# A change to a kernel

A Trainium2 kernel in Tile. Each change is traced through the code before it is run; then its result is given, and at the end why.

## The inputs

From the reference program:

~~~python
D_MODEL = 1024
BATCH = 1
SEQ = 512
DEPTH = 2
GRID_W = 64
CTX_LEN = 256
EPS = 1e-6
CONV_DIM = 512
CONV_K = 31
MLSTM_HEADS = 4
MLSTM_DIM = 1024
MLSTM_HEAD_DIM = MLSTM_DIM // MLSTM_HEADS
MLSTM_CHUNK = 64
M_INIT = -1e30
ATTN_HEADS = 8
ATTN_KV_HEADS = 2
ATTN_GROUP = ATTN_HEADS // ATTN_KV_HEADS
ATTN_HEAD_DIM = 64
ATTN_DIM = ATTN_HEADS * ATTN_HEAD_DIM
KV_DIM = ATTN_KV_HEADS * ATTN_HEAD_DIM
Q_BLOCK = 128
ROPE_THETA = 10000.0
D_FF = 2816
FFN_CONV_K = 3
N_BRANCH = 3
IN_SIZES = (2 * CONV_DIM, 3 * MLSTM_DIM, MLSTM_DIM, 4 * MLSTM_HEADS, ATTN_DIM, KV_DIM, KV_DIM, N_BRANCH * D_MODEL)
N_IN = sum(IN_SIZES)
kernel_name = "hybrid_conv_mlstm_gqa_prefix_dit_block"
_drawn_inputs = setup_inputs
def setup_inputs(seed: int = 0) -> dict:
    key = jax.random.key(seed)
    ks = jax.random.split(key, 32)
    f32 = jnp.float32
    D = D_MODEL
    L = DEPTH
    def nrm(i, shape, scale):
        return jax.random.normal(ks[i], shape, f32) * scale
    fb = jnp.linspace(3.0, 6.0, MLSTM_HEADS, dtype=f32)
    zh = jnp.zeros((MLSTM_HEADS,), f32)
    gate_base = jnp.concatenate([zh, fb, zh, fb])
    return {
        "x": nrm(0, (BATCH, SEQ, D), 1.0),
        "c": nrm(1, (BATCH, D), 1.0),
        "ctx": nrm(2, (BATCH, CTX_LEN, D), 1.0),
        "c_ctx": nrm(3, (D,), 1.0),
        "ada_w": nrm(4, (L, D, 6 * D), 0.5 * D ** -0.5),
        "ada_b": nrm(5, (L, 6 * D), 0.02),
        "norm1_w": 1.0 + nrm(6, (L, D), 0.02),
        "norm2_w": 1.0 + nrm(7, (L, D), 0.02),
        "w_in": nrm(8, (L, D, N_IN), D ** -0.5),
        "branch_gate_b": nrm(9, (L, N_BRANCH * D), 0.02),
        "conv_dw_w": nrm(10, (L, CONV_K, CONV_DIM), CONV_K ** -0.5),
        "conv_dw_b": nrm(11, (L, CONV_DIM), 0.02),
        "conv_ln_w": 1.0 + nrm(12, (L, CONV_DIM), 0.02),
        "conv_ln_b": nrm(13, (L, CONV_DIM), 0.02),
        "w_conv_out": nrm(14, (L, CONV_DIM, D), CONV_DIM ** -0.5),
        "mlstm_gate_b": gate_base + nrm(15, (L, 4 * MLSTM_HEADS), 0.1),
        "mlstm_norm_w": 1.0 + nrm(16, (L, MLSTM_DIM), 0.02),
        "w_mlstm_out": nrm(17, (L, MLSTM_DIM, D), MLSTM_DIM ** -0.5),
        "q_norm_w": 1.0 + nrm(18, (L, ATTN_HEAD_DIM), 0.02),
        "k_norm_w": 1.0 + nrm(19, (L, ATTN_HEAD_DIM), 0.02),
        "w_attn_out": nrm(20, (L, ATTN_DIM, D), ATTN_DIM ** -0.5),
        "w_out": nrm(21, (L, D, D), D ** -0.5),
        "ffn_w_up": nrm(22, (L, D, 2 * D_FF), D ** -0.5),
        "ffn_conv_w": nrm(23, (L, FFN_CONV_K, 2 * D_FF), FFN_CONV_K ** -0.5),
        "ffn_conv_b": nrm(24, (L, 2 * D_FF), 0.02),
        "ffn_w_down": nrm(25, (L, D_FF, D), D_FF ** -0.5),
    }
def setup_inputs(seed=0):
    import zlib
    import numpy as np
    out = dict(_drawn_inputs(seed))
    spreads = {}
    factors = {'norm1_w': 7.08,
     'norm2_w': 6.32,
     'branch_gate_b': 8.0,
     'conv_dw_b': 8.0,
     'conv_ln_w': 8.0,
     'conv_ln_b': 8.0,
     'mlstm_norm_w': 8.0,
     'q_norm_w': 8.0,
     'k_norm_w': 8.0,
     'ffn_conv_b': 6.809}
    for name, (base, spread) in spreads.items():
        noise = np.random.default_rng([zlib.crc32(name.encode()), seed]).standard_normal(out[name].shape)
        drawn = base * np.exp(spread * noise) if base else spread * noise
        out[name] = jnp.asarray(drawn.astype(out[name].dtype))
    for name, factor in factors.items():
        out[name] = (out[name] * factor).astype(out[name].dtype)
    return out
~~~

## The kernel

This version passes the check below. Parts that the changes do not touch are left out, as marked.

~~~python
from collections import deque
from contextlib import ExitStack
import numpy as np
import concourse.bass as bass
import concourse.tile as tile
from concourse import mybir
F32 = mybir.dt.float32
F32R = mybir.dt.float32r
AF = mybir.ActivationFunctionType
ALU = mybir.AluOpType
AX = mybir.AxisListType
PSUM = bass.MemoryType.PSUM
DRAM = bass.MemoryType.DRAM
D = 1024
KC = D // 128
L = 512
C = 256
T = L + C
DEPTH = 2
EPS = 1e-6
CONV = 512
TAPS = 31
HALF = TAPS // 2
NH = 4
HD = 256
AH = 8
DFF = 2816
NF = DFF // 128
GRID_W = 64
GP = HALF + L + HALF + C + HALF
CW = L + HALF + C
XO, CO = HALF, HALF + L + HALF
NEG = -1e30
O_CONV, O_Q, O_K, O_V, O_O = 0, 1024, 2048, 3072, 4096
O_G, O_AQ, O_AK, O_AV, O_BG = 5120, 5136, 5648, 5776, 5904
UNIT = 4
BLOCKS = (1400, 1368)
HEADS = [["c o0 o1 q v", "0:D1 2:S0 6:R0 9:S1 18:D2 22:V0 24:R1 26:S2 41:R2 44:V1 60:V2 60:D*"]] * 3 +     [["c o0 o1 b b x0", "0:D1 2:S0 6:R0 9:S1 18:D2 24:R1 26:S2 28:V0 40:R2 44:V1 52:s 56:V2"]]
HEADS1 = [["c o1 q v", "2:S0 4:D1 18:R0 25:S1 41:R1 42:V0 60:V1 60:D*"]] + [["c o0 o1 q v", "2:S0 4:D1 18:R0 25:S1 41:R1 42:V0 61:V1 61:D*"]] * 2 +     [["c o0 o1 b b x0", "2:S0 4:D1 15:R0 21:S1 35:R1 38:V0 51:V1 51:s"]]
# ... lines 40 to 50 stand in the diff
ENGINES = {mybir.EngineType.PE, mybir.EngineType.DVE, mybir.EngineType.Activation, mybir.EngineType.Pool,
           mybir.EngineType.SP}
def span(a, n=128):
    return tuple(range(a, a + n))
def ffn_order(opt):
    out, waiting, i = [], None, 0
    groups = opt["fgroups"]
    for g, n in enumerate(groups):
        for j in range(n):
            if g < len(groups) - 1 and j == min(opt["skew"], n - 1) and waiting:
                out.append(waiting)
                waiting = None
            out.append(("up", i + j, 1))
        if waiting:
            out.append(waiting)
        waiting = ("down", i, n)
        i += n
    return out + [waiting]
PARS = dict(n1=(0, 8), adab=(8, 48), n2=(56, 8), cb=(64, 4), gb=(68, 1), qw=(69, 1), kw=(70, 1), fw0=(71, 66), fb0=(137, 22),
            bg=(159, 24), cw=(183, 124), lnw=(307, 4), lnb=(311, 4), mnw=(315, 8), fw1=(323, 66), fb1=(389, 22))
NPAR, NPRE, NHALF = 411, 56, 159
def layout(inp):
    f = {k: np.asarray(v) for k, v in inp.items()}
    x, ctx = f["x"][0], f["ctx"][0]
    arr = {}
    arr["xt"] = np.ascontiguousarray(np.concatenate([x, ctx], 0).T.reshape(KC, 128, T))
    cc = np.zeros((128, KC, 2), np.float32)
    cc[:, :, 0] = f["c"][0].reshape(KC, 128).T
    cc[:, :, 1] = f["c_ctx"].reshape(KC, 128).T
    arr["cc"] = cc
    arr["aw"] = np.ascontiguousarray(
        f["ada_w"].reshape(DEPTH, KC, 128, 6, 1024).transpose(0, 3, 1, 2, 4))
    par = np.zeros((DEPTH, 128, NPAR), np.float32)
    def put(l, name, a):
        o, n = PARS[name]
        par[l, :, o:o + n] = a
    for l in range(DEPTH):
        cols = lambda v: v.reshape(-1, 128).T
        put(l, "n1", cols(f["norm1_w"][l]))
        put(l, "n2", cols(f["norm2_w"][l]))
        put(l, "adab", cols(f["ada_b"][l]))
        put(l, "bg", cols(f["branch_gate_b"][l]))
        put(l, "cw", f["conv_dw_w"][l].reshape(TAPS, 4, 128).transpose(2, 1, 0).reshape(128, 124))
        put(l, "cb", cols(f["conv_dw_b"][l]))
        put(l, "lnw", cols(f["conv_ln_w"][l]))
        put(l, "lnb", cols(f["conv_ln_b"][l]))
        g = f["mlstm_gate_b"][l]
        gb = np.zeros((128, 1), np.float32)
        for i, p in ((0, 0), (1, 64), (2, 32), (3, 96)):
            gb[p:p + 4, 0] = g[4 * i:4 * i + 4]
        put(l, "gb", gb)
        put(l, "mnw", cols(f["mlstm_norm_w"][l]))
        put(l, "qw", np.concatenate([f["q_norm_w"][l]] * 2)[:, None])
        put(l, "kw", np.concatenate([f["k_norm_w"][l]] * 2)[:, None])
        fw, fb = f["ffn_conv_w"][l].reshape(3, 2 * NF, 128).transpose(2, 1, 0), cols(f["ffn_conv_b"][l])
        for i in range(2):
            put(l, f"fw{i}", fw[:, i * NF:i * NF + NF].reshape(128, 66))
            put(l, f"fb{i}", fb[:, i * NF:i * NF + NF])
    arr["par"] = par
    i128 = np.eye(128, dtype=np.float32)
    bd = np.kron(np.eye(2), np.ones((64, 1))).astype(np.float32)
    t, s = np.meshgrid(np.arange(128), np.arange(128))
    mf = np.where(t >= s, 0.0, NEG).astype(np.float32)
    mb = np.where(t <= s, 0.0, NEG).astype(np.float32)
    sel = np.zeros((128, 8), np.float32)
    for g in range(4):
        for q in range(2):
            sel[32 * g + q, 2 * g + q] = 1
    selrow = np.zeros((128, 8), np.float32)
    for i in range(8):
        selrow[(i % 4) + 32 * (i // 4), i] = 1
    arr["cst"] = np.concatenate([i128, mf, mb, np.ones((128, 1), np.float32), bd, sel, selrow], 1)
    n_freq = 16
    inv = np.float32(10000.0) ** (-np.arange(n_freq, dtype=np.float32) / np.float32(n_freq))
    row = np.repeat(np.arange(L // GRID_W, dtype=np.float32), GRID_W)
    col = np.tile(np.arange(GRID_W, dtype=np.float32), L // GRID_W)
    ang = np.concatenate([row[:, None] * inv, col[:, None] * inv], 1).astype(np.float32)
    cos, sin = np.cos(ang).T, np.sin(ang).T
    arr["rope"] = np.stack([np.concatenate([cos] * 4, 0), np.concatenate([sin, -sin] * 2, 0)], 1).astype(np.float32)
    return arr
# ... lines 131 to 149 left out
RAW, PB, CB = 3, 4, 10
# ... lines 151 to 161 left out
                self.pool.tile([128, UNIT * 128], F32, tag="raw", bufs=RAW, name=f"raw{self.l}_{u}")
# ... lines 163 to 233 left out
def build(tc, A):
# ... lines 235 to 237 left out
    with ExitStack() as es:
# ... lines 239 to 241 left out
        wp = es.enter_context(tc.tile_pool(name="wp", bufs=3))
        tp = es.enter_context(tc.tile_pool(name="tp", bufs=1))
# ... lines 244 to 246 left out
        class Two:
            def __init__(self):
                self.tiles = mm(512), mm(512)
            def __getitem__(self, at):
                p_, c_ = at
# ... lines 252 to 267 left out
        def alloc(tag, bufs, w, dt=F32):
            return tp.tile([128, w], dt, tag=tag, name=nm(tag), bufs=bufs)
        def big():
            return xp.tile([128, T], F32, tag="big", name=nm("big"))
        def t3(w=T):
            return alloc("t3", 3, w)
        def sg2():
            return alloc("sig", 2, T)
        def tb(dt=F32, w=T):
            return alloc("B", 8, w, dt)
        def tcc(dt=F32, w=T):
            return alloc("C", CB, w, dt)
        def tac(w, dt=F32):
            return alloc("AC", 4, w, dt)
        def tgl(w, dt=F32):
            return alloc("G", 2, w, dt)
# ... lines 284 to 340 left out
        def ada(l, vecs):
# ... lines 342 to 348 left out
                load()
                yield
            for vec in vecs:
                acc = pv()
                for k in range(KC):
                    r = ahead.popleft()
                    for g in range(4):
                        pe.matmul(acc[32 * g:32 * g + 32, 0:256], cs[:, k, :], r[g // 2][:, g % 2 * 256:g % 2 * 256 + 256],
                                  start=(k == 0), stop=(k == KC - 1), tile_position=(0, 32 * g))
                    load()
                    yield
                yield from ada_end(l, vec, acc)
                yield
        def ada_end(l, vec, acc):
            rows = t3()[:, 0:256]
            copy(rows, acc[:, 0:256])
            yield
            tr = sm()
            for j in range(2):
                pe.matmul(tr[:, 8 * j:8 * j + 8], rows[:, 128 * j:128 * j + 128], sel, start=True, stop=True)
            dve.tensor_tensor(
                out=mods[l][:, vec * 8:vec * 8 + 8, :].rearrange("p (g j) s -> p g j s", g=4),
                in0=tr[:, 0:16].rearrange("p (j g s) -> p g j s", j=2, g=4),
                in1=par(l, "adab", vec * 8, 8).rearrange("p (g j o) -> p g j o", g=4, o=1).to_broadcast([128, 4, 2, 2]),
                op=ALU.add)
        def ada_first():
            room = [tb] * 8 + [tcc] * 8 + [lambda w: tac(w)] * 4 + [lambda w: alloc("P", PB, w)] * 4 + \
                   [lambda w: tgl(w)] * 2 + [lambda w: alloc("sig", 2, w)] * 2 + [lambda w: alloc("rb", 2, w)] * 2 + \
                   [lambda w, t=t: xp.tile([128, T], F32, tag=t, name=nm(t))[:, 0:w] for t in ("hh", "hl")]
            room = iter(room)
            parts = [(f, vec) for f in range(2) for vec in (1, 0)]
            loaded = []
            def load(f, vec):
                rs = []
                for k in range(KC):
                    rs.append(next(room)(w=512))
                    sp.dma_start(out=rs[k], in_=A["aw"][0, vec, k, :, 512 * f:512 * f + 512])
                loaded.append(rs)
            def product(f, vec, rs):
                acc, row = pv(), t3()[:, 0:512] if vec else alloc("den", 1, 512)
                for k in range(KC):
                    c_ = 32 * (k % 4)
                    pe.matmul(acc[c_:c_ + 32, :], cs[:, k, :], rs[k][:, 0:512], start=(k < 4), stop=(k >= 4), tile_position=(0, c_))
                copy(row, acc)
                return f, vec, row
            def end(f, vec, row):
                tr = sm()
                for g in range(4):
                    pe.matmul(tr[:, 2 * g:2 * g + 2], row[:, 128 * g:128 * g + 128], pick, start=True, stop=True)
                o = vec * 8 + 4 * f
                dve.tensor_tensor(out=mods[0][:, o:o + 4, :], in0=tr[:, 0:8].rearrange("p (g s) -> p g s", s=2),
                                  in1=par(0, "adab", o, 4).rearrange("p (g o) -> p g o", o=1).to_broadcast([128, 4, 2]),
                                  op=ALU.add)
            for p_ in parts[:3]:
                load(*p_)
            W.load(RAW)
            load(*parts[3])
            yield
            a = product(*parts[0], loaded[0])
            b = product(*parts[1], loaded[1])
            end(*a)
            end(*b)
            yield
            a = product(*parts[2], loaded[2])
            yield
            b = product(*parts[3], loaded[3])
            end(*a)
            yield
            end(*b)
            yield
        def ada_dve(l, vec, streams=2):
            accs = [[alloc("P", PB, 512) for _ in range(2)] for _ in range(streams)]
            order = [(k, j) for k in range(KC) for j in range(2)]
            ahead = ada_load(l, vec, *order[0])
            yield
            for i, (k, j) in enumerate(order):
                r_, ahead = ahead, ada_load(l, vec, *order[i + 1]) if i + 1 < len(order) else None
                for q in range(streams):
                    a_ = accs[q][j]
                    if k == 0:
                        dve.tensor_scalar(out=a_, in0=r_, scalar1=cs[:, k, q:q + 1], scalar2=None, op0=ALU.mult)
                    else:
                        dve.scalar_tensor_tensor(out=a_, in0=r_, scalar=cs[:, k, q:q + 1], in1=a_, op0=ALU.mult, op1=ALU.add)
                yield
            acc = pv()
            for q in range(streams):
                for g in range(4):
                    pe.matmul(acc[32 * g:32 * g + 32, 0:256], unit[:, 1 - q:33 - q],
                              accs[q][g // 2][:, (g % 2) * 256:(g % 2) * 256 + 256],
                              start=(q == 0), stop=(q == streams - 1), tile_position=(0, 32 * g))
            yield from ada_end(l, vec, acc)
            yield
        pending = []
        def background(n=1):
            for _ in range(n):
                while pending:
                    try:
                        next(pending[0])
                        break
                    except StopIteration:
                        pending.pop(0)
        def background_all():
            while pending:
                background()
        X, XC = (0, L, 0), (L, C, 1)
        XA, XB = (0, L // 2, 0), (L // 2, L // 2, 0)
        def ones_sum(src, a, n):
            ps = sm()
            for i, s_ in enumerate(src):
                pe.matmul(ps[:, 0:n], one.to_broadcast([128, 128]), s_[:, a:a + n], start=(i == 0),
                          stop=(i == len(src) - 1))
            return ps
        def spread(src, w, row=0):
            r = sm()
            for g in range(4):
                pe.matmul(r[:, g * w:g * w + w], ident[:, 32 * g + row:32 * g + row + 1].to_broadcast([128, 128]), src[:, 0:w],
                          start=True, stop=True)
            return r
        def send_rows(out, src, w, row=0):
            for g in range(4):
                (sp, act)[g % 2].dma_start(out=out[:, g * w:g * w + w],
                             in_=src[32 * g + row:32 * g + row + 1, 0:w].rearrange("p (o n) -> p o n", o=1).to_broadcast([1, 128, w]))
        def row_sums(srcs, a, w):
            ps = sm()
            for i, s_ in enumerate(srcs):
                for g in range(4):
                    pe.matmul(ps[32 * g:32 * g + 32, 0:w], one.to_broadcast([128, 32]), s_[:, a + g * w:a + g * w + w],
                              start=(i == 0), stop=(i == len(srcs) - 1), tile_position=(0, 32 * g))
            return ps
        def rsqrt(out, sums, scale):
            act.activation(out=out, in_=sums, func=AF.Sqrt, scale=scale, bias=eps)
            dve.reciprocal(out, out)
        def rstd(srcs, a, n, cnt):
            w = n // 4
            ps = row_sums(srcs, a, w)
            y = srcs[-1][:, a:a + w]
            rsqrt(y, ps[:, 0:w], 1.0 / cnt)
            return spread(y, w)
        def half_sums(src, a, n):
            w, sums = n // 2, sm()
            for g in range(4):
                b = a + (g % 2) * w
                pe.matmul(sums[32 * g:32 * g + 32, 0:w], hsel[g // 2].to_broadcast([128, 32]), src[:, b:b + w], start=True,
                          stop=True, tile_position=(0, 32 * g))
            rsqrt(src[:, a:a + w], sums[:, 0:w], 1.0 / 64)
        def half_spread(src, a, n):
            w, r = n // 2, sm()
            for c_ in range(2):
                for v_ in range(2):
                    g = 2 * v_ + c_
                    pe.matmul(r[64 * v_:64 * v_ + 64, c_ * w:c_ * w + w],
                              ident[:, 32 * g:32 * g + 1].to_broadcast([128, 64]), src[:, a:a + w], start=True, stop=True,
                              tile_position=(0, 64 * v_))
            return r[:, 0:n]
        class Norm:
            def __init__(self, l, nw, sc0, sh0, opt):
                self.opt = opt
                self.l, self.sc0, self.sh0, self.nw = l, sc0, sh0, nw
                self.acc = alloc("rs", 2, T)
                self.last = {}
                self.amul = None
                self.hs = []
            def square(self, k, x, seg):
                o, n, s = seg
                if k == 0:
                    act.activation(out=self.acc[:, o:o + n], in_=x[:, o:o + n], func=AF.Square)
# ... lines 515 to 517 left out
                if k < KC - 1:
                    dve.tensor_tensor(out=self.acc[:, o:o + n], in0=self.acc[:, o:o + n], in1=q[:, o:o + n], op=ALU.add)
                else:
                    self.last[seg] = q
            def scale_early(self, xs, every):
                ps, y, at = sm(), self.last[every][:, 0:T // 4], ((0, L // 4, 0), (L, C // 4, L // 4))
                for o, w, c_ in at:
                    for i, s_ in enumerate((self.acc, self.last[every])):
# ... lines 526 to 528 left out
                rsqrt(y, ps[:, 0:T // 4], 1.0 / D)
                r = mm(T)
                for o, w, c_ in at:
# ... lines 532 to 557 left out
            def block_parts(self, y, seg, k):
# ... lines 559 to 561 left out
                lo_part(hl[:, o:o + n], y, hh[:, o:o + n], dve if k in self.opt["dve_lo"] else pool)
# ... lines 563 to 569 left out
            def apply(self, xs, seg, n, each):
                self.parts()
                o, w = seg[0], seg[1] // 4
                ps = row_sums([self.acc, self.last[seg]], o, w)
                y = self.last[seg][:, o:o + w]
                rsqrt(y, ps[:, 0:w], 1.0 / D)
# ... lines 576 to 614 left out
        norm = Norm(0, "n1", 8, 0, OPT[0])
        more = lambda u: alloc("P", PB, UNIT * 128)
        room = lambda: tac(UNIT * 128, F32R)
        W = Weights(nc, A["ws"], 0, wp, more, room)
        first = ada_first()
        next(first)
# ... lines 621 to 624 left out
        for f in range(2):
            next(first)
            norm.factors(4 * f, 4)
            for k in range(4 * f, 4 * f + 4):
                for seg in (X, XC):
                    norm.apply_scaled(xs, seg, [k])
                if k == 1:
                    next(first)
                elif k == 2:
                    next(first)
# ... lines 635 to 637 left out
        for l in range(DEPTH):
            opt = OPT[l]
            on = lambda name: dict(a=act, d=dve, p=pool)[opt[name]]
# ... lines 641 to 680 left out
            def mgates(gp):
# ... lines 682 to 698 left out
                rm = sg2()
# ... lines 700 to 746 left out
                for dr in range(2):
                    for i in range(2):
                        g_ = 32 * (2 * dr + i)
                        act.activation(out=emt[g_:g_ + NH], func=AF.Exp,
                                       in_=em[32 * dr:32 * dr + NH, :].rearrange("p (b q n) -> p b q n", q=2, n=128)[:, :, i, :])
# ... lines 752 to 811 left out
            def conv_in(i, pa, pg):
                sg = sg2()
# ... lines 814 to 835 left out
            def o_gate(h, j):
                def done(ps):
                    t = alloc("rs", 2, T)
# ... lines 839 to 842 left out
            gates = iter(opt["gates"])
            def bgate():
                g = next(gates)
                def done(ps):
                    t = sg2()
# ... lines 848 to 850 left out
                return proj(w_in(span(O_BG + g[0] * D + g[1] * 128)), hs, own, done)
            rope = []
            def qk_norm(ps, sts, nw, t):
# ... lines 854 to 856 left out
                    act.activation(out=sq[:, a:b], in_=ps[:, a:b], func=AF.Square)
                    act.activation(out=t[:, a:b], in_=ps[:, a:b], func=AF.Identity, scale=nw)
                yield 3
                for o, n, s in sts:
                    half_sums(sq, o, n)
                yield 4
                for o, n, s in sts:
                    r = half_spread(sq, o, n)
                    dve.tensor_tensor(out=t[:, o:o + n], in0=t[:, o:o + n], in1=r, op=ALU.mult)
                while len(rope) < 2:
                    rope.append(alloc("rb", 2, 512))
                    act.dma_start(out=rope[-1], in_=A["rope"][:, len(rope) - 1])
                u = t3()
                for a in range(4):
                    b = a ^ 1
                    dve.tensor_tensor(out=u[32 * a:32 * a + 32, 0:L], in0=t[32 * b:32 * b + 32, 0:L],
                                      in1=rope[1][32 * b:32 * b + 32, :], op=ALU.mult)
                dve.tensor_tensor(out=t[:, 0:L], in0=t[:, 0:L], in1=rope[0], op=ALU.mult)
                dve.tensor_tensor(out=t[:, 0:L], in0=t[:, 0:L], in1=u[:, 0:L], op=ALU.add)
            ocs = {}
            def chunk(c_):
                def done(ps):
                    ocs[c_] = tgl(T) if c_ < 2 else tb() if c_ == 2 else alloc("rs", 2, T)
                    fill.chain(qk_norm(ps, own, par(l, "qw"), ocs[c_]))
                return proj(w_in(span(O_AQ + c_ * 64, 64) + span(O_AQ + (c_ + 4) * 64, 64)), hs, own, done)
            groups = ([(4, 1)] if wc else []) + [(0, 0), (2, 0)]
            def decay(h, grp, pieces):
                b0, s = grp
                qs = slice(b0 * 128, b0 * 128 + 256)
                rb = alloc("rb", 2, 512)
                for dr in range(2):
                    act.dma_start(out=rb[:, dr * 256:dr * 256 + 256],
                                  in_=rdram[h + 32 * dr:h + 32 * dr + 1, qs].to_broadcast([128, 256]))
                yield opt["rows_gap"]
                if s == 0:
                    full = [2, 3] if b0 == 0 else [0, 1]
                    for c_ in range(2):
                        t = tcc()
                        pieces.append((4 + c_, t, 0, 0, 512, 0))
                        pieces.append((full[c_], t, 512, 256 if b0 == 0 else 0, 256, 512))
                t = tcc()
                pieces.append((b0, t, 0, 0, 384, 0))
                pieces.append((b0 + 1, t, 384, 128, 384, 512))
                for masked in (False, True):
                    if masked:
                        pool.tensor_tensor(out=rb.rearrange("p (d q n) -> p d q n", d=2, q=2),
                                           in0=rb.rearrange("p (d q n) -> p d q n", d=2, q=2),
                                           in1=cst[:, 128:384].rearrange("p (d o n) -> p d o n", d=2, o=1)
                                           .to_broadcast([128, 2, 2, 128]), op=ALU.add)
                        yield opt["mask_gap"]
                    for key, t, off, a0, w, _ in pieces:
                        for x in range(w // 128):
                            c0 = a0 + x * 128
                            dr, qb = c0 // 256, b0 + (c0 % 256) // 128
                            if (qb == key) == masked:
                                act.activation(out=t[:, off + x * 128:off + x * 128 + 128], in_=rb[:, c0:c0 + 128],
                                               func=AF.Exp, bias=bcol(dr, h, key, qb))
            def scores(grp, q, k, pieces, pair):
                b0, s = grp
                qs = slice(b0 * 128, b0 * 128 + 256)
                ps = sm()
                for n_, (key, t, off, a0, w, _) in enumerate(pieces[2 * pair:2 * pair + 2]):
                    sc = ps[:, n_ * 256:n_ * 256 + 256]
                    ksl = slice(key * 128, key * 128 + 128)
                    for dd in range(2):
                        (kh, kl), (qh, ql) = k[dd], q[dd]
                        for i, (a_, b_) in enumerate(((kh, qh), (kh, ql), (kl, qh))):
                            pe.matmul(sc, a_[:, ksl], b_[:, qs], start=(n_ == 0 and dd == 0 and i == 0),
                                      stop=(dd == 1 and i == 2), skip_group_check=True)
                for n_, (key, t, off, a0, w, _) in enumerate(pieces[2 * pair:2 * pair + 2]):
                    sc = ps[:, n_ * 256:n_ * 256 + 256]
                    if w == 512:
                        v_ = t[:, off:off + 512].rearrange("p (a n) -> p a n", a=2)
                        dve.scalar_tensor_tensor(out=v_, in0=sc.rearrange("p (o n) -> p o n", o=1).to_broadcast([128, 2, 256]),
                                                 scalar=1.0 / 16, in1=v_, op0=ALU.mult, op1=ALU.mult)
                        continue
                    x = a0
                    while x < a0 + w:
                        n = min(a0 + w, (x // 256 + 1) * 256) - x
                        dst = t[:, off + x - a0:off + x - a0 + n]
                        dve.scalar_tensor_tensor(out=dst, in0=sc[:, x % 256:x % 256 + n], scalar=1.0 / 16, in1=dst,
                                                 op0=ALU.mult, op1=ALU.mult)
                        x += n
            def denominators(grp, pieces):
                acc = alloc("den", 1, 512)
                add = lambda out, a, b: dve.tensor_tensor(out=out, in0=a, in1=b, op=ALU.add)
                if grp[1] == 0:
                    (_, t0, *_), (_, t1, *_) = pieces[0], pieces[2]
                    add(acc, t0[:, 0:512], t1[:, 0:512])
                    for key, t, off, a0, w, _ in (pieces[1], pieces[3], pieces[4], pieces[5]):
                        add(acc[:, a0:a0 + w], acc[:, a0:a0 + w], t[:, off:off + w])
                else:
                    t = pieces[0][1]
                    dve.tensor_copy(acc[:, 0:128], t[:, 0:128])
                    dve.tensor_copy(acc[:, 384:512], t[:, 384 + 256:768])
                    add(acc[:, 128:384], t[:, 128:384], t[:, 384:640])
                return acc
            def normalise(h, i, pieces, acc):
                b0 = groups[i][0]
                parts[h, i] = []
                dps = row_sums([acc], 0, 128)
                dn = alloc("rd", 2, 128)
                dve.tensor_tensor(out=dn, in0=dps[:, 0:128], in1=emt[:, b0 // 2, :], op=ALU.max)
                dve.scalar_tensor_tensor(out=dn, in0=dps[:, 0:128], scalar=-1.0, in1=dn, op0=ALU.mult, op1=ALU.max)
# ... lines 961 to 967 stand in the diff
                        pool.tensor_tensor(out=t[:, 0:256], in0=t[:, 0:256], in1=t[:, 256:512], op=ALU.add)
                    elif w == 384:
                        a_, b_ = t[:, off:off + 128], t[:, off + 256:off + 384]
                        pool.tensor_tensor(out=a_ if mo == 0 else b_, in0=a_, in1=b_, op=ALU.add)
                    parts[h, i].append([key, t[:, mo:mo + 256]])
                yield 2
                weight_parts(parts[h, i][:PB])
            def weight_parts(some):
                for part in some:
                    part.append(alloc("P", PB, 512, F32R))
                    copy(part[2][:, 0:256], part[1])
                for _, src, p_ in some:
                    lo_part(p_[:, 256:512], src, p_[:, 0:256])
            def apply_v(ps, parts, ki, v):
                vh, vl = v
                key, _, p_ = parts[ki]
                ph, pl = p_[:, 0:256], p_[:, 256:512]
                for dd in range(2):
                    vo = (key % 3) * 256 + dd * 128
                    for i, (v_, b_) in enumerate(((vh, ph), (vh, pl), (vl, ph))):
                        pe.matmul(ps[:, dd * 256:dd * 256 + 256], v_[key // 3][:, vo:vo + 128], b_,
                                  start=(ki == 0 and i == 0 and dd == 0), stop=(ki == len(parts) - 1 and i == 2),
                                  skip_group_check=True)
            og, ogs = [], {}
            def head_squares(ht, o, n):
                sq = [t3(), t3()]
                for dd in range(2):
                    act.activation(out=sq[dd][:, o:o + n], in_=ht[dd][:, o:o + n], func=AF.Square)
                dve.tensor_tensor(out=sq[0][:, o:o + n], in0=sq[0][:, o:o + n], in1=sq[1][:, o:o + n], op=ALU.add)
                return sq
            def head_apply(h, ht, o, n, r):
                for dd in range(2):
                    dve.scalar_tensor_tensor(out=ht[dd][:, o:o + n], in0=ht[dd][:, o:o + n], scalar=par(l, "mnw", 2 * h + dd),
                                             in1=r, op0=ALU.mult, op1=ALU.mult)
                    gated(ht[dd][:, o:o + n], ht[dd][:, o:o + n], sigs[h, dd][:, o:o + n])
            def head_norm(h, ht):
                sq = head_squares(ht, 0, tq)
                yield 4
                w = tq // 4
                ps = row_sums([sq[0]], 0, w)
                y = sq[0][:, 0:w]
                rsqrt(y, ps[:, 0:w], 1.0 / HD)
                r = sq[1][:, 0:tq]
                yield opt["send_gap"]
                send_rows(r, y, w)
                yield opt["norm_gap"]
                head_apply(h, ht, 0, tq, r)
            def group_norm(h, ht, o, n):
                sq = head_squares(ht, o, n)
                yield 2
                w = n // 4
                ps = row_sums([sq[0]], o, w)
                y = sq[0][:, o:o + w]
                rsqrt(y, ps[:, 0:w], 1.0 / HD)
                yield 3
                head_apply(h, ht, o, n, spread(y, w)[:, 0:n])
                normed.append(o)
                for dd in range(2) if len(normed) == len(groups) else ():
                    splits(2 * h + dd, 0, tq)
            normed = []
            def splits(i, o, n):
                if i not in ogs:
                    ogs[i] = tb(F32R), tcc(F32R)
                hi, lo = ogs[i]
                copy(hi[:, o:o + n], og[i][:, o:o + n])
                lo_part(lo[:, o:o + n], og[i][:, o:o + n], hi[:, o:o + n])
            pieces, accs, parts, qks, hts = {}, {}, {}, {}, {}
            def head_step(h, what, i):
                at = h, i
                if what == "D":
                    pieces[at] = []
                    yield from decay(h, groups[i], pieces[at])
                elif what == "S":
                    q, k = qk_of[h][0:2], qk_of[h][2:4]
                    for pair in range(len(pieces[at]) // 2):
                        scores(groups[i], q, k, pieces[at], pair)
                        if pair < len(pieces[at]) // 2 - 1:
                            yield opt["score_gap"]
                    accs[at] = denominators(groups[i], pieces[at])
                elif what == "R":
                    yield from normalise(h, i, pieces.pop(at), accs.pop(at))
                elif what == "V":
                    ps, ps_parts = pv(), parts.pop(at)
                    for ki in range(len(ps_parts)):
                        if ki:
                            yield 1
                        apply_v(ps, ps_parts, ki, v_of[h])
                        if ki + PB < len(ps_parts):
                            weight_parts([ps_parts[ki + PB]])
                    if h not in hts:
                        hts[h] = [big(), big()]
                        og.extend(hts[h])
                    o = groups[i][0] * 128
                    for dd in range(2):
                        copy(hts[h][dd][:, o:o + 256], ps[:, dd * 256:dd * 256 + 256])
                    if h == NH - 1:
                        fill.chain(group_norm(h, hts[h], o, 256))
                    elif i == len(groups) - 1:
                        fill.chain(head_norm(h, hts[h]))
                elif what == "s":
                    for j in range(2 * NH - 2):
                        splits(j, 0, tq)
                        yield 1
            def head(h):
                adds, steps = opt["heads"][h]
                for what in adds.split():
                    if what == "c":
                        fill.add(conv(h))
                    elif what[0] == "o":
                        fill.add(o_gate(h, int(what[1])))
                    elif what[0] == "x":
                        fill.add(chunk(int(what[1])))
                    elif what == "b":
                        fill.add(bgate())
                    elif what == "q":
                        fill.add(*[qk_part(h + 1, i) for i in range(4)])
                    elif what == "v":
                        fill.add(v_proj(h + 1))
                pos = 0
                for step in steps.split():
                    at, what = step.split(":")
                    fill.run(int(at) - pos)
                    pos = int(at)
                    if what == "D*":
                        for i in range(opt["early"]):
                            fill.chain(head_step(h + 1, "D", i))
                    else:
                        fill.chain(head_step(h, what[0], int(what[1:] or 0)))
            g_ = proj(w_in(tuple(gate)), hs, both, lambda ps: fill.chain(mgates(ps)))
            for what in opt["first"].split():
                if what == "g":
                    fill.add(g_)
                elif what == "G":
                    fill.add(abreast(g_, qk_part(0, 0)), *[qk_part(0, i) for i in range(1, 4)])
                elif what in "qQK":
                    fill.add(*[qk_part(0, i) for i in dict(q=range(4), Q=(0, 1), K=(2, 3))[what]])
                elif what == "v":
                    fill.add(v_proj(0))
                elif what == "o":
                    fill.add(o_gate(0, 0))
            if l:
                fill.run(3)
                fill.chain(norm.apply(xs, segs[1], 7, 1))
            fill.drain(1)
            fill.settle()
            for i in range(opt["early"]):
                fill.chain(head_step(0, "D", i))
            fill.drain()
            for h in range(NH):
                head(h)
                fill.drain()
            mg = {}
            def mlstm_out(m):
                def done(ps):
                    mg[m] = big()
                    gated(mg[m][:, 0:tq], ps[:, 0:tq], sgs[1, m][:, 0:tq])
                return proj([("w_mlstm_out", k * 128, span(m * 128)) for k in range(KC)], (ogs[k] for k in range(KC)), own, done)
            csegs = [(o, 0 if s == 0 else L + HALF, n) for o, n, s in own]
            def conv_norm():
                while taps:
                    yield 1
                s01, q01 = alloc("rs", 2, T), alloc("rs", 2, T)
# ... lines 1130 to 1154 left out
            og_ = [mlstm_out(m) for m in range(opt["partial"])]
# ... lines 1156 to 1168 left out
            def key_parts():
                yield from qk_norm(mx_.pop("kp"), both, par(l, "kw"), kn)
                yield 2
                for v_ in range(2):
# ... lines 1173 to 1178 left out
                    o0 = 64 - 64 * v_
                    pool.memset(b[oth, :].bitcast(F32), 0.0)
                    pool.memset(b[o0:o0 + 4, :].bitcast(F32), 1.0)
# ... lines 1182 to 1221 left out
            heads, ready = {}, set()
            def prepare(i):
                v_, qn = i % 2, ocs[i // 2]
                own_, oth = slice(64 * v_, 64 * v_ + 64), slice(64 - 64 * v_, 128 - 64 * v_)
                o0 = 64 - 64 * v_
# ... lines 1227 to 1231 left out
                heads[i] = q1, q2
                mx = tp.tile([128, 8], F32, tag="mx", name=nm("mx"), bufs=2)
                mc = tp.tile([128, 8], F32, tag="mc", name=nm("mc"), bufs=2)
                yield opt["first_max"]
                for o, n, s in own:
                    q0, nb = o // 128, n // 128
                    for to, keys_, per in ((mx, slice(0, L), banks[1] // L), (mc, slice(L, T), banks[1] // C)):
# ... lines 1239 to 1243 left out
                        for qb in range(q0, q0 + nb, per):
# ... lines 1245 to 1250 left out
                            if keys_.start == 0 or qb + per < q0 + nb:
                                yield opt["prep"]
# ... lines 1253 to 1257 left out
                    dve.scalar_tensor_tensor(
                        out=q2[o0:o0 + nb, o:o + n].rearrange("p (i n) -> p i n", i=nb),
# ... lines 1260 to 1300 left out
            def attend(j):
                i, qo, n_q, b, ki, _ = items[j]
                assert i in ready
                v_, (q1, q2) = i % 2, heads[i]
# ... lines 1305 to 1308 left out
                ph, pl = alloc("P", PB, 512, F32R), alloc("P", PB, 512, F32R)
                if ki in opt["exp2"]:
# ... lines 1311 to 1313 left out
                if ki not in opt["exp2"]:
                    dve.tensor_copy(ph[:, 0:n_q], p_[:, 0:n_q])
                lo_part(pl[:, 0:n_q], p_[:, 0:n_q], ph[:, 0:n_q], pool if ki in opt["lo_pool"] else dve)
                ps_[j] = ph, pl
            def weigh(j):
# ... lines 1319 to 1328 left out
                if last:
                    rc, w = alloc("den", 1, 512), n_q // 2
# ... lines 1331 to 1333 left out
                    for x, at in enumerate((oth, own_)):
                        dve.tensor_tensor(out=oc[own_, qo + x * w:qo + x * w + w], in0=o_[own_, x * w:x * w + w],
                                          in1=rc[at, 0:w], op=ALU.mult)
# ... lines 1337 to 1372 left out
            norm = Norm(l, "n2", 32, 24, opt)
# ... lines 1374 to 1451 left out
            for kind, i0, n_g in ffn_order(opt):
# ... lines 1453 to 1472 left out
                else:
                    norm = Norm(l + 1, "n1", 8, 0, OPT[l + 1])
# ... lines 1475 to 1489 left out
def kernel(**inputs):
# ... lines 1491 to 1502 left out
    return np.ascontiguousarray(got.reshape(D, L).T).reshape(1, L, D)
~~~

## The check

Each version is built for the chip and then run in the instruction-level simulator with its race detector on. The run must end, and the outputs must be finite and agree with the reference within bounds. A version can fail by a data race, a semaphore race, a deadlock, NaN or inf, wrong values, a read of memory that it has not written, or a refusal by the build. The simulator fills memory that was never written with NaN and refuses most reads of bytes that still belong to an earlier tile. Tile gives a tile its slot at its first write; tiles of one tag take their slots in the order in which the code first writes them, while other ready work may be reordered; a deadlock over slots is found when the kernel is built. The race detector takes semaphore waits and drains, with what follows from them, as order. Queue order serves between TensorE's matmuls and transposes, except in the row-tile case below; on another engine it does not order a compute instruction's write after an earlier compute instruction's read, whatever the distance. It also counts as data races, when nothing orders them, two engines on one PSUM bank and 32-partition quadrant, reads included; two matmuls from different row tiles of one tiling mode into one bank and quadrant; and two Pool instructions in which different Q7 cores both read or both write the same 16 partitions, the cores being counted from each operand's start partition. A wait on an engine's compute instruction covers its earlier compute instructions. Most reads of SBUF or PSUM bytes last written under another tensor's name are refused, padding included.

## Change 1, to the kernel above

~~~diff
--- before.py
+++ after.py
@@ -40,11 +40,11 @@
 COMMON = dict(
     gates=[(branch, m) for branch in (1, 0, 2) for m in range(KC)],
     rows_gap=4, mask_gap=2, prep=2)
-OPT = [dict(COMMON, partial=2, score_gap=5, heads=HEADS, early=1, first_max=5, send_gap=2, norm_gap=8, first="G v",
+OPT = [dict(COMMON, partial=2, score_gap=5, heads=HEADS, early=1, first_max=5, send_gap=2, norm_gap=8, later=0, first="G v",
             fgroups=[4, 4, 4, 4, 2, 4], skew=2,
             exp2=(0, 1, 2, 3, 4, 5), lo_pool=(0, 1, 2, 5),
             ylo="p", add="d", dve_lo=(0, 2, 4, 6)),
-       dict(COMMON, partial=3, score_gap=4, heads=HEADS1, early=1, first_max=8, send_gap=3, norm_gap=11, first="Q g K o v",
+       dict(COMMON, partial=3, score_gap=4, heads=HEADS1, early=1, first_max=8, send_gap=3, norm_gap=11, later=2, first="Q g K o v",
             fgroups=[4, 3, 4, 4, 3, 4], skew=1,
             exp2=(0, 1, 2), lo_pool=(2, 5),
             ylo="d", add="p", dve_lo=(0, 1, 3, 5, 6, 7))]
@@ -961,7 +961,7 @@
                 dve.reciprocal(dn, dn)
                 yield opt["send_gap"]
                 send_rows(acc, dn, 128, h)
-                yield opt["norm_gap"]
+                yield opt["norm_gap"] + (opt["later"] if h < NH - 1 else 0)
                 for key, t, off, a0, w, mo in pieces:
                     dve.tensor_tensor(out=t[:, off:off + w], in0=t[:, off:off + w], in1=acc[:, a0:a0 + w], op=ALU.mult)
                     if w == 512:
~~~

### Trace

1. The hunks.
 - `OPT[0]` gains `later=0` and `OPT[1]` gains `later=2`. These are host-side build constants.
 - In `normalise`, the yield after `send_rows` becomes `opt["norm_gap"] + (opt["later"] if h < NH - 1 else 0)`. No instruction, operand or shape is new. The multiplies by `acc` (tag "den", one buffer), the folds on Pool and the "P" tiles of `weight_parts` are emitted later among the fill work.

2. Values. `yield a + b` yields the sum. `h` is the argument of `normalise`, and `opt` comes from the layer loop. Both dictionaries hold `later`, so there is no missing key. Layer 0 yields 8 as before. Layer 1 yields 13 for h = 0, 1, 2 and 11 for h = 3.

3. Is the weighted part ready when V starts? `apply_v` unpacks `key, _, p_ = parts[ki]`, which fails if `weight_parts` has not yet appended the third item. In layer 1, with positions taken as units of fill, R costs 3 + 13 + 2 = 18.
 - Head 0: R0 at 18 ends at 36 and V0 starts at 42. R1 at 41 ends at 59 and V1 starts at 60.
 - Heads 1 and 2: the same R positions, with V1 at 61.
 - Head 3: unchanged, 35 + 16 = 51, with `51:V1`.

 The filler's code is left out. Head 3 already works with a margin of zero, so a yield total equal to the distance is enough. Head 0 keeps a margin of one, and its order holds.

4. "P" slots, `PB = 4`. R1 takes four at 59. V0 starts at 42 and yields 1 between keys. A (0,0) or (2,0) group has six pieces, so V0's last product comes at 47, and it takes its fifth and sixth tiles at 42 and 43. Its readers are all emitted before 59. V1 takes its extra tiles at 60 and 61 (61 and 62 in heads 1 and 2), after the products on the tiles they replace. The next head's R0 starts at 18, long after V1 ends. The order of "P" first writes is unchanged.

5. "den" has one slot. S1 starts at 25, has three pairs with `score_gap=4`, and reaches `denominators` at 25 + 8 = 33. R0's multiplies by the old `acc` came at 18 + 3 + 11 = 32 and now come at 34. The new `acc` is therefore first written in the code at 33, before the old one's last reads. Does that close a cycle?
 - The new tile's add must wait until the old tile's readers are finished.
 - Those readers are `dve.tensor_tensor(out=t..., in0=t..., in1=acc...)`. They need the group 0 `t` tiles, finished by S0, and the rows that `send_rows(acc, dn, 128, h)` emitted at 21.
 - They write in place and ask for no new slot. They read neither the new `acc` nor group 1's pieces.

 The held add is the first write of its tile. Other ready work may pass it, so the multiplies can issue and free the slot. The dependency graph has no cycle; the cost is at most a wait.

6. Can the new `acc` overwrite rows that the old multiplies still read? The names are separate tiles, and the slot is given at first write only after all accessors of the old tile are done. Late readers are accessors too. Each `normalise` receives its own tile through `accs.pop(at)`, with `at = h, i`, so there is no mix-up. The two DMA queues of `send_rows` write disjoint column ranges `g * w`, and each multiply depends on those that write the columns it reads. The Trainium skill's DMA page says only the full semaphore count means the data has landed; the wait follows the tile dependency, not the gap, so a longer gap cannot weaken it.

7. The next use of "den". R1's multiplies now come at 41 + 16 = 57. The next head's S0 begins at 2 and reaches `denominators` at 10 of that head. There is no overlap. In head 3, R0 reads at 15 + 14 = 29 and S1 writes at 21 + 8 = 29, both unchanged.

8. "C" tiles. A group's three `t` tiles are read last in V through `weight_parts([ps_parts[ki + PB]])`, at 43 and 61, both unmoved. The tiles last read in `normalise` move from 57 to 59. If a projection's "C" tile is first written between those points, it waits on reads that need ready operands and "P" slots freed by V0. D* first writes its tiles no earlier than 60 + 4, after 61. The qk code is left out.

9. "rd", "rb" and PSUM. `dn` is read at `send_rows`, before the changed yield. No `sm()` or `pv()` tile is held across it, so bank use does not move.

10. Weighing. Arithmetic and operands are the same, and only emission order shifts. The riskiest access is the late read of the old `acc` after the next "den" tile's first write. It is closed by the in-place multiply, which depends on nothing from the new tile. A slot deadlock at build is the remaining possibility. The forecast is a pass.

Verdict before the run: it passes the check (chance of passing: 80 in 100).

### Result

The version deadlocked.

~~~text
DeadlockException: Deadlock detected!
Tile raw1_30_16964 (needed by I-16965, InstDMACopy from kernel.py::163) is waiting for a slot of tag 'raw' of pool 'wp' (bufs=3); all of that tag's slots are held by raw1_27_16839, raw1_28_16874, raw1_29_16932.
Tile den_1656_16905 (needed by I-16906, InstTensorTensor from kernel.py::942) is waiting for a slot of tag 'den' of pool 'tp' (bufs=1); all of that tag's slots are held by den_1641_16709.
If the tiles on a line above must be live at the same time, raise bufs= for their tag or give some of them another tag.
  line 1498, in kernel: with tile.TileContext(nc, schedule_with_timeline_sim=True) as tc:
~~~

## Trying a fix

The message says that den_1656, first written by the add I-16906, waits for tag "den", whose one slot den_1641 holds. In heads 0 to 2 of layer 1, R0's multiplies by the old `acc` now come at 18 + 3 + 13 = 34, not 32, while S1 reaches `denominators` at 25 + 4 + 4 = 33. The changed yield thus put the new tile's first write before the old tile's last reads, which step 5 saw but took for a mere wait. That raw1_30 also waits, on raw1_27 to raw1_29, is likely the same stall reaching the weights. A repair must bring the reads first again. Moving S1 by the same two units does so without a second buffer and keeps `later=2`. Head 3 gets no delay.

~~~diff
--- before.py
+++ after.py
@@ -37,5 +37,5 @@
 BLOCKS = (1400, 1368)
 HEADS = [["c o0 o1 q v", "0:D1 2:S0 6:R0 9:S1 18:D2 22:V0 24:R1 26:S2 41:R2 44:V1 60:V2 60:D*"]] * 3 +     [["c o0 o1 b b x0", "0:D1 2:S0 6:R0 9:S1 18:D2 24:R1 26:S2 28:V0 40:R2 44:V1 52:s 56:V2"]]
-HEADS1 = [["c o1 q v", "2:S0 4:D1 18:R0 25:S1 41:R1 42:V0 60:V1 60:D*"]] + [["c o0 o1 q v", "2:S0 4:D1 18:R0 25:S1 41:R1 42:V0 61:V1 61:D*"]] * 2 +     [["c o0 o1 b b x0", "2:S0 4:D1 15:R0 21:S1 35:R1 38:V0 51:V1 51:s"]]
+HEADS1 = [["c o1 q v", "2:S0 4:D1 18:R0 27:S1 41:R1 42:V0 60:V1 60:D*"]] + [["c o0 o1 q v", "2:S0 4:D1 18:R0 27:S1 41:R1 42:V0 61:V1 61:D*"]] * 2 +     [["c o0 o1 b b x0", "2:S0 4:D1 15:R0 21:S1 35:R1 38:V0 51:V1 51:s"]]
 COMMON = dict(
     gates=[(branch, m) for branch in (1, 0, 2) for m in range(KC)],
~~~

S1 now reaches `denominators` at 27 + 8 = 35, one unit after R0's multiplies at 34, the margin that the passing version had. R1 starts at 41, still after 35, and its multiplies at 57 precede the next head's new "den" tile. No slot is added. The remaining risk is the shifted use of PSUM tiles among the left-out fill work, or a slot wait around 59 that the first deadlock hid; both look small. Chance of passing: 86 in 100.

The patched version passed the check.

The pass agrees with the count that two units restore the order; the positions are units of the filler, whose code is left out, so the order is reckoned from start positions and yields and not read from a printed schedule. The patched version was not run on a chip. It cures the fault, keeps `later=2` whole and gives up S1's earlier start in heads 0 to 2. "A repair must bring the reads first again" is too strong: a second buffer for tag "den", whose calls read `alloc("den", 1, 512)`, is another place, if space allows; it was not tried. The raw stall stays a guess at left-out lines.

## Why change 1 failed

A tag with one buffer lets a new tile in only after the old tile's last accessor, and Tile takes first writes of a tag in code order. A first write emitted ahead of those accessors can therefore hold up work that they stand behind. Nothing but the start positions in `HEADS1` and the yields in `normalise` and `head_step` kept the multiplies ahead; no dependency did.

On a chip. The build stops while the instructions are being ordered, so no program exists and nothing reaches a chip.

The trace in hindsight. Step 5 went wrong. It found the exact inversion, then closed it with "Other ready work may pass it, so the multiplies can issue and free the slot." It assumed that being ready in data was enough, and followed only the multiplies' operands. It did not ask whether the multiplies stand behind the held add in emission. Which left-out lines tie these together is not shown. The patched version moves S1's start alone, which bears out that the order decided the case.

Step 6 is sound: the slot is withheld until the late multiplies are done, and that same rule held den_1656 back once the order was inverted. Step 8 has a group's three `t` tiles read last in V. The parts left for V, `ps_parts[4]` and `ps_parts[5]`, lie on the third tile alone; the other two are read last in `normalise`. It also puts V1's last read at 61; with `61:V1` in heads 1 and 2 it is 62, still before `D*` writes there at 61 + 4. Step 10 repeated the closure of step 5 ("It is closed by the in-place multiply") and so named a slot deadlock only as a remaining possibility.

To carry over. When a change moves the last accesses of a tile or the first write of a later tile of its tag, and the tag has one buffer, recompute those accesses against the next first write of the tag wherever the code emits them; if the write now comes first in the code and the accesses can stand behind it, treat a slot deadlock as the leading forecast, even when the late readers' own operands are ready.
